# A change to a kernel

A Trainium2 kernel in raw Bass. Each change is traced through the code before it is run; then its result is given, and at the end why.

## The inputs

From the reference program:

~~~python
D_MODEL = 1024
BATCH = 1
SEQ = 256
DEPTH = 2
N_MIXERS = 2
N_GLA_LAYERS = (DEPTH + 1) // 2
N_ATTN_LAYERS = DEPTH // 2
GRID_W = 64
GLA_HEADS = 4
GLA_KEY_DIM = D_MODEL // 2
GLA_VAL_DIM = D_MODEL
GLA_DK = GLA_KEY_DIM // GLA_HEADS
GLA_DV = GLA_VAL_DIM // GLA_HEADS
GLA_GATE_RANK = 16
GLA_GATE_NORMALIZER = 16.0
GLA_CHUNK = 64
GLA_IN_DIM = 2 * GLA_KEY_DIM + 2 * GLA_VAL_DIM + 2 * GLA_GATE_RANK
ATTN_HEAD_DIM = 128
ATTN_Q_HEADS = D_MODEL // ATTN_HEAD_DIM
ATTN_KV_HEADS = 2
ATTN_GROUP = ATTN_Q_HEADS // ATTN_KV_HEADS
ATTN_QKV_DIM = (ATTN_Q_HEADS + 2 * ATTN_KV_HEADS) * ATTN_HEAD_DIM
QUERY_BLOCK = 128
ROPE_THETA = 10000.0
ROPE_PAIRS_PER_AXIS = ATTN_HEAD_DIM // 4
D_FF = 2816
CONV_WIDTH = 3
NORM_EPS = 1e-6
N_A = (DEPTH + 1) // 2
N_B = DEPTH // 2
WIDTH = 3 * D_MODEL // 2
LRU_HEADS = 12
LRU_BLOCK = WIDTH // LRU_HEADS
CONV_A = 4
CONV_B = 3
LRU_C = 8.0
_drawn_inputs = setup_inputs
def setup_inputs(seed=0):
    out = dict(first_inputs(seed))
    for name, value in second_inputs(seed + 1).items():
        if name != "x":
            out[name + "_2"] = value
    return out
def setup_inputs(seed=0):
    import zlib
    import numpy as np
    out = dict(_drawn_inputs(seed))
    spreads = {}
    factors = {'norm_mix': 3.498,
     'norm_ffn': 4.679,
     'gla_norm': 7.648,
     'attn_q_norm': 8.0,
     'attn_k_norm': 8.0,
     'ffn_b_conv': 4.774,
     'norm_g_2': 3.184,
     'a_conv_b_2': 9.587,
     'a_gate_b_2': 33.029,
     'final_g_2': 8.026}
    for name, (base, spread) in spreads.items():
        noise = np.random.default_rng([zlib.crc32(name.encode()), seed]).standard_normal(out[name].shape)
        drawn = base * np.exp(spread * noise) if base else spread * noise
        out[name] = __import__('jax').numpy.asarray(drawn.astype(out[name].dtype))
    for name, factor in factors.items():
        out[name] = (out[name] * factor).astype(out[name].dtype)
    return out
~~~

## The kernel

This version passes the check below. Parts that the changes do not touch are left out, as marked.

~~~python
import math
from contextlib import ExitStack
import numpy as np
import concourse.bass as bass
from concourse import mybir
P = 128
D = 1024
S = 256
T = S // P
KC = D // P
EPS = 1e-6
GLA_HEADS, GLA_DK, GLA_DV, GLA_RANK, CHUNK = 4, 128, 256, 16, 64
GLA_KEYS = GLA_HEADS * GLA_DK
GATE_NORM = 16.0
Q_HEADS, KV_HEADS, HD = 8, 2, 128
GROUP = Q_HEADS // KV_HEADS
D_FF = 2816
WIDTH = 1536
LRU_HEADS = WIDTH // P
# ... lines 20 to 22 left out
RING = 6
FFN_ITERS = D_FF // 256
LRU_ITERS = LRU_HEADS // 2
SC_ITERS = WIDTH // P
U_Q, U_K, U_V, U_G, U_GO = 0, 2, 4, 8, 12
U_FFN = [16, 59]
# ... lines 29 to 32 left out
U_LRU = U_FFN[1] + FFN_UNITS
U_SC = U_LRU + 3 * LRU_ITERS
UNITS = U_SC + 3 * SC_ITERS
def sc_half(u):
    n = u - U_SC
    return n == 3 * SC_ITERS - 1 or (n >= 2 and (n - 2) % 3 == 2)
NORMS = ["mix0", "turn", "ffn0", "mix1", "ffn1", "lru", "sc"]
C_GAMMA = {n: KC * i for i, n in enumerate(NORMS)}
C_FFN = [KC * len(NORMS) + i * 8 * D_FF // P for i in range(2)]
C_GB = C_FFN[1] + 8 * D_FF // P
C_LCONV = C_GB + 2 * GLA_HEADS
C_LGB = C_LCONV + 5 * LRU_HEADS
C_LAM = C_LGB + 2 * LRU_HEADS
C_SCONV = C_LAM + LRU_HEADS
N_PAR = C_SCONV + 3 * SC_ITERS
R_FINAL, R_QN, R_KN = 0, D, D + HD
N_ROW = R_KN + HD
# ... lines 50 to 58 stand in the diff
    return first, full
GEN, FULL = generations()
def lru_plan():
    units, u = {}, U_LRU
    for j in range(LRU_ITERS + 2):
        for kind, e in (("x", j), ("g", j), ("d", j - 2)):
            if 0 <= e < LRU_ITERS:
# ... lines 66 to 69 left out
def up_unit(base, e, k):
    return base + k if e == 0 else base + 3 * e - 1 + k
# ... lines 72 to 83 left out
HI = {n: (1 + KC) * i - (KC if i else 0) for i, n in enumerate(NORMS)}
LO = KC
WARM = 29
N_CONSTS = 2
COPIES = 3
RANKS = COPIES * 2 * GLA_RANK
# ... lines 90 to 95 stand in the diff
    def __init__(self, eng, sem):
        self.eng, self.sem, self.n, self.per, self.i = eng, sem, 0, 0, 0
    def mark(self, ins):
        ins.then_inc(self.sem, 1)
        self.n += 1
    def wait(self):
        self.eng.wait_ge(self.sem, self.n + self.per * self.i)
    def enter(self, per, i):
        self.per, self.i, self.start = per, i, self.n
# ... lines 105 to 107 left out
def two_block_kernel(nc, x_in, stream, par_in, row_in, wr_in, gup_in, gatew_in, rope_in, out):
# ... lines 109 to 111 left out
    with ctx:
        def sem(name):
            return ctx.enter_context(nc.semaphore(name))
        top = (nc.sbuf_base + 63) // 64 * 64
        def put(name, shape, dt=f32, at=None):
            nonlocal top
            offset = top if at is None else at
            if at is None:
                top += (4 * int(np.prod(shape[1:])) + 31) // 32 * 32
            return nc.alloc_sbuf_tensor_at(name, shape, dt, offset=offset)
        raw = put("raw", [P, RAW, UNIT])
# ... lines 123 to 130 stand in the diff
        gup = put("gup", [RANKS, 2, GLA_KEYS], f32r)
        rope = put("rope", [P, T, 2, HD])
        ident = put("ident", [P, P])
        causal = put("causal", [P, T, P])
        chunk_on = put("chunk_on", [P, S])
        power = put("power", [P, 20])
# ... lines 137 to 142 left out
        a_hi = put("a_hi", [P, 2, 2, S], f32r)
        a_lo = put("a_lo", [P, 2, 2, S], f32r)
        stage_at = top
        gatew_at = nc.sbuf_usable_end // 64 * 64 - 4 * LRU_HEADS * 2 * P
        gatew = put("gatew", [P, LRU_HEADS, 2 * P], at=gatew_at)
        def stage(at, end, *buffers):
            made = []
            for name, shape in buffers:
                made.append(put(name, shape, at=at))
                at += (4 * int(np.prod(shape[1:])) + 31) // 32 * 32
            assert at <= end, (buffers[0][0], at - end)
            return made
        sbuf_end = nc.sbuf_usable_end
        v, qT, kT, la = stage(stage_at, sbuf_end, ("v", [P, T, D]), ("qT", [P, GLA_HEADS, S]),
                              ("kT", [P, GLA_HEADS, S]), ("la", [P, 2, GLA_HEADS, S]))
        wr_hi = put("wr_hi", [P, KC, RANKS], f32r, at=stage_at)
        wr_lo = put("wr_lo", [P, KC, RANKS], f32r, at=stage_at + 4 * KC * RANKS)
        gup_raw = put("gup_raw", [RANKS, 2, GLA_KEYS], at=stage_at + 4 * (T * D + 2 * GLA_HEADS * S))
        lt, = stage(xn_at, stage_at, ("lt", [P, 2, GLA_HEADS, S]))
        ep, en, ed, dd, qd, ki, kd, qt, kt = stage(
# ... lines 163 to 169 stand in the diff
            ("pos", [P, T, Q_HEADS]), ("neg", [P, T, Q_HEADS]))
        rtmp, tabs, nb, sm, mx = stage(xn_at + 4 * D, stage_at, ("rtmp", [P, D]), ("tabs", [P, 2, 2, T, HD]),
                                   ("nb", [P, 2, T]), ("sm", [P, 2, T]), ("mx", [P, 2, T]))
        sq = put("sq", [P, D], at=xn_at)
        pt = put("pt", [P, 2, T, S], at=xn_at)
        kn = put("kn", [P, T, KV_HEADS * HD], at=xn_at + 4 * D + 2 * D)
        pm = put("pm", [P, 2, T, S], at=xn_at + 4 * D)
# ... lines 177 to 183 stand in the diff
        consts_loaded, gatew_loaded = sem("consts_loaded"), sem("gatew_loaded")
        rows_loaded = sem("rows_loaded")
        bank_done = sem("bank_done")
# ... lines 187 to 192 left out
        used = sem("used")
        filled = sem("filled")
        ring_free = sem("ring_free")
# ... lines 196 to 212 left out
        taps_ready = sem("taps_ready")
        gate_ready = sem("gate_ready")
        act_ready = sem("act_ready")
        a_hi_ready, a_lo_ready = sem("a_hi_ready"), sem("a_lo_ready")
# ... lines 217 to 222 left out
        probs_ready = sem("probs_ready")
        probs_turned = sem("probs_turned")
        pt_ready = sem("pt_ready")
# ... lines 226 to 232 stand in the diff
        branch_used = sem("branch_used")
        out_ready, out_stored = sem("out_ready"), sem("out_stored")
        act_own, dve_own, pool_own = sem("act_own"), sem("dve_own"), sem("pool_own")
        def turned_at(name, t, kc, n=1):
            if (name, t) == ("turn", 1):
                return ring[:, kc // 4, kc % 4 * P:(kc % 4 + n) * P]
# ... lines 239 to 247 left out
        def _(sp):
# ... lines 249 to 254 left out
            sp.dma_start(par[:, :], par_in).then_inc(consts_loaded, 16)
            sp.dma_start(wr[:, :, :], wr_in.rearrange("p (c n) -> p c n", c=KC)).then_inc(consts_loaded, 16)
# ... lines 257 to 345 left out
        def _(act):
            own = Chain(act, act_own)
            def split(u, i=0, half=False):
                n = UNIT // 2 if half else UNIT
                act.wait_ge(raw_loaded[u % RAW], 16 * (u // RAW + 1) + 16 * (RING // RAW) * i)
# ... lines 351 to 356 stand in the diff
                        act.wait_ge(*((half_added, T * LAYERS.index(name) + t + 1), (acc_free[t], FREED[name]))[half])
                    at = slice(half * 512, (half + 1) * 512)
                    nc.scalar.activation(xn[:, t, at], x[:, t, at], ACT.Square, scale=D ** -0.5,
# ... lines 360 to 373 left out
            def boundary(name):
# ... lines 375 to 378 left out
                nc.scalar.activation(xn[:, 0, 0:512], x[:, 0, 0:512], ACT.Copy, scale=rstd[:, 0:1]).then_inc(xn_front, 1)
# ... lines 380 to 416 left out
            def exps(h):
# ... lines 418 to 420 left out
                nc.scalar.activation(ep[:, :, :], la[:, :, h, :], ACT.Exp, scale=1.0 / GATE_NORM).then_inc(exps_ready, 1)
                nc.scalar.activation(en[:, :, :], la[:, :, h, :], ACT.Exp, scale=-1.0 / GATE_NORM).then_inc(exps_ready, 1)
                nc.scalar.activation(ed[:, :, :], dd[:, :, :], ACT.Exp, scale=1.0 / GATE_NORM).then_inc(exps_ready, 1)
            exps(0)
            split(9)
            act.wait_ge(used, U_V + 4)
            for t in range(T):
                nc.scalar.activation(v[:, t, :], acc[:, t, :], ACT.Copy).then_inc(v_ready, 1)
# ... lines 429 to 433 left out
            act.wait_ge(used, U_G + 4)
            for t in range(T):
                nc.scalar.activation(sg[:, t, :], acc[:, t, :], ACT.Silu).then_inc(sg_ready, 1)
            split(16)
            for t in range(T):
                for h in range(GLA_HEADS):
                    if h % 2 == 0:
                        act.wait_ge(filled, FULL["o"] + 2 * t + h // 2)
                    c = GLA_HEADS * t + h
                    last = nc.scalar.activation(xn[:, t, h * GLA_DV:(h + 1) * GLA_DV], o_of(t, h), ACT.Square, accum_out=stat[:, c:c + 1])
                    own.mark(last) if h < GLA_HEADS - 1 else last.then_inc(sumsq, 1)
            turned0("turn")
# ... lines 446 to 470 stand in the diff
                    for e in (1, 2):
                        step(e, i)
                step(FFN_ITERS - 2)
                step(FFN_ITERS - 1, last=True)
            sums(0, "ffn0")
# ... lines 476 to 485 left out
            act.wait_ge(ring_free, GEN["kv"] + 2)
# ... lines 487 to 490 left out
            for t in range(T):
                if t == 0:
                    act.wait_ge(q_tile, 1)
                else:
                    act.wait_ge(used, U_AQ + 4)
# ... lines 496 to 503 left out
            for h in range(Q_HEADS + 4):
# ... lines 505 to 514 left out
                if h < Q_HEADS:
# ... lines 516 to 518 left out
                    for t in range(T):
                        nc.scalar.activation(pm[:, h % 2, t, :], ring[:, SCORE_BANKS[h % 2], t * S:(t + 1) * S], ACT.Exp,
                                             bias=nb[:, h % 2, t:t + 1], scale=pos[:, t, h:h + 1],
# ... lines 522 to 530 left out
            for j in range(LRU_ITERS + 1):
# ... lines 532 to 552 left out
                if j < LRU_ITERS:
# ... lines 554 to 556 left out
                    for k in range(2):
                        c = C_LCONV + 5 * (2 * j + k)
                        last = nc.scalar.activation(xc[:, k, :], xb[:, k, :], ACT.Identity,
                                                    scale=par[:, c + 3:c + 4], bias=par[:, c + 4:c + 5])
                    last.then_inc(taps_ready, 1)
                if j:
                    for k in range(2):
                        h = 2 * e + k
                        nc.scalar.activation(aa[:, k, :], rg[:, k, :], ACT.Exp, scale=sp8[:, h:h + 1]).then_inc(decay_ready, 1)
# ... lines 566 to 569 left out
                if j < LRU_ITERS:
                    act.wait_ge(used, LRU_UNIT["g", j] + 1)
                    if j:
                        act.wait_ge(gate_free, j)
                    nc.scalar.activation(sgate[:, :, :], ring[:, GATE_BANK, :].rearrange("p (k s) -> p k s", k=2),
                                         ACT.Sigmoid).then_inc(gate_ready, 1)
                for u in plan[1]:
                    split(u)
                if j:
                    act.wait_ge(act_ready, STEP_LRU + e + 1)
                    act.wait_ge(used, LRU_UNIT["d", e - 2] + 1 if e >= 2 else U_LRU)
                    nc.scalar.activation(a_hi[:, e % 2, :, :], actl[:, :, :], ACT.Copy).then_inc(a_hi_ready, 1)
                for u in plan[2]:
                    split(u)
            boundary("sc")
            for u in range(U_SC + 2, U_SC + 4):
# ... lines 586 to 610 stand in the diff
                    sc_step(e, i)
            sc_step(SC_ITERS - 3)
            sc_step(SC_ITERS - 2, splits=1)
            sc_step(SC_ITERS - 1, splits=0)
# ... lines 615 to 617 left out
        def _(dve):
            own = Chain(dve, dve_own)
            def split(u, i=0, half=False):
                n = UNIT // 2 if half else UNIT
                dve.wait_ge(hi_split, u + 1 + RING * i)
                nc.vector.tensor_tensor(w_lo[:, u % RING, 0:n], raw[:, u % RAW, 0:n], w_hi[:, u % RING, 0:n].bitcast(f32),
                                        ALU.subtract).then_inc(lo_split, 1)
            def normed(name, t, half):
                dve.wait_ge(rms_ready, RMS[name] + t + 1)
                at = slice(half * 512, (half + 1) * 512)
                nc.vector.tensor_scalar(xn[:, t, at], x[:, t, at], rstd[:, t:t + 1], None, ALU.mult).then_inc(xn_ready, 1)
            def front(name, t=0, b=0):
                c = C_GAMMA[name] + 4 * b
                dve.wait_ge(x_turned, HALVES * NTH[name] + 2 * t + b + 1)
                nc.vector.tensor_tensor(h_hi[:, 4 * b:4 * b + 4, t * P:(t + 1) * P],
                                        turned_at(name, t, 4 * b, 4).rearrange("p (k s) -> p k s", k=4),
                                        par[:, c:c + 4].unsqueeze(2).to_broadcast([P, 4, P]), ALU.mult).then_inc(h_front, 1)
# ... lines 635 to 659 left out
            def residual(layer, units, t, halves=(0, 1)):
                for half in halves:
                    if (t, half) != (T - 1, 1):
                        dve.wait_ge(bank_done, (2 * T - 1) * (layer - 1) + 2 * t + half + 1)
                    else:
                        dve.wait_ge(used, units)
                    at = slice(half * 512, (half + 1) * 512)
                    nc.vector.tensor_tensor(x[:, t, at], acc[:, t, at], x[:, t, at], ALU.add).then_inc(
                        (half_added, acc_free[t])[half], 1)
            def boundary(layer, units, name):
# ... lines 670 to 675 left out
                if name != "mix1":
                    low(name)
                else:
# ... lines 679 to 684 stand in the diff
                dve.wait_ge(x_loaded[t], 16)
                for half in range(2):
                    normed("mix0", t, half)
# ... lines 688 to 694 left out
            nc.vector.tensor_tensor(copies(wr_lo), wr[:, :, :].unsqueeze(2).to_broadcast([P, KC, COPIES, 2 * GLA_RANK]),
                                    copies(wr_hi).bitcast(f32), ALU.subtract).then_inc(wr_lo_ready, 1)
# ... lines 697 to 701 left out
            own.wait()
            nc.vector.tensor_tensor(rt[lower, :], ring[lower, GEN["rank"] % 4, 0:S], rt[lower, :].bitcast(f32),
                                    ALU.subtract).then_inc(ring_free, 1)
            dve.wait_ge(gup_hi_ready, 1)
            lower = slice(4 * GLA_RANK, RANKS)
            nc.vector.tensor_tensor(gup[lower, :, :], gup_raw[lower, :, :], gup[lower, :, :].bitcast(f32),
                                    ALU.subtract).then_inc(gup_ready, 1)
            def evicted(n):
                if n < 2:
                    dve.wait_ge(used, U_Q + n + 1)
                    nc.vector.tensor_scalar(qT[:, 2 * n:2 * n + 2, :], two(GEN["q"] + n), GLA_DK ** -0.5, None,
                                            ALU.mult).then_inc(ring_free, 1)
# ... lines 714 to 775 left out
            def products(h):
# ... lines 777 to 780 left out
                C = CHUNK
# ... lines 782 to 815 left out
            for t in range(T):
                dve.wait_ge(rms_ready, RMS["gla"] + t + 1)
                for h in range(GLA_HEADS):
                    at = slice(h * GLA_DV, (h + 1) * GLA_DV)
# ... lines 820 to 832 left out
            for half in range(2):
                normed("ffn0", 0, half)
            split(18)
            front("ffn0")
            residual(1, U_GO + 4, 1)
            for half in range(2):
                normed("ffn0", 1, half)
# ... lines 840 to 874 stand in the diff
                    for e in (1, 2):
                        step(e, i)
# ... lines 877 to 883 stand in the diff
                split(u)
            for t in range(T):
                if t == 0:
                    dve.wait_ge(filled, FULL["kv"])
                else:
                    dve.wait_ge(used, U_KV + 2)
                nc.vector.tensor_copy(kv[:, t, :], ring[:, (GEN["kv"] + t) % 4, :]).then_inc(ring_free, 1)
            split(U_AO)
            def rotate(o, a, tmp, heads, n, t, freed=None):
# ... lines 893 to 905 left out
                own.wait()
# ... lines 907 to 909 left out
            nc.vector.tensor_reduce(out=stat[:, 16:16 + NK], in_=sq[:, 0:NK * HD].rearrange("p (g n) -> p g n", g=NK),
                                    axis=AX.X, op=ALU.add).then_inc(head_sumsq, 1)
# ... lines 912 to 914 left out
            for t in range(T):
                scale = rstd[:, 16 + t * KV_HEADS:16 + (t + 1) * KV_HEADS].unsqueeze(2).to_broadcast([P, KV_HEADS, HD])
# ... lines 917 to 921 left out
            for t in range(T):
# ... lines 923 to 934 left out
                if t == 0:
                    split(U_AO + 2)
                    dve.wait_ge(filled, FULL["kT"])
                    nc.vector.tensor_copy(kT2[:, :, :], two(GEN["kT"])).then_inc(ring_free, 1)
            for b in range(4):
                dve.wait_ge(filled, FULL["qT"] + b)
                nc.vector.tensor_copy(qT2[:, 2 * b:2 * b + 2, :], two(GEN["qT"] + b)).then_inc(ring_free, 1)
            for h in range(Q_HEADS + 4):
                if h < Q_HEADS:
# ... lines 944 to 949 left out
                    own.wait()
                    nc.vector.tensor_tensor(nb[:, h % 2, :], mx[:, h % 2, :], neg[:, :, h], ALU.mult).then_inc(nb_ready, 1)
                e = h - 4
                if e >= 0:
                    dve.wait_ge(heads_hi_ready, e + 1)
                    nc.vector.tensor_tensor(h_lo[:, e, :], acc[:, 0, (e % 2) * 512:(e % 2) * 512 + S], h_hi[:, e, :].bitcast(f32),
                                            ALU.subtract).then_inc(o_free, 1)
                e = h - 1
                if 0 <= e < Q_HEADS:
                    dve.wait_ge(exp_ready, 2 * e + 2)
                    own.mark(nc.vector.reciprocal(mx[:, e % 2, :], sm[:, e % 2, :]))
                    own.wait()
                    nc.vector.tensor_tensor(pm[:, e % 2, :, :], pm[:, e % 2, :, :], mx[:, e % 2, :].unsqueeze(2).to_broadcast([P, T, S]),
                                            ALU.mult).then_inc(probs_ready, 1)
# ... lines 964 to 970 stand in the diff
            split(U_LRU + 4)
            for j in range(LRU_ITERS + 1):
                e, plan = j - 1, LRU_AHEAD[j]
                if j:
                    dve.wait_ge(ri_ready, 2 * e + 2)
                    own.wait()
                    dve.wait_ge(conv_ready, e + 1)
                    if e:
                        dve.wait_ge(a_lo_ready, STEP_LRU + e)
                    nc.vector.tensor_tensor(iu[:, :, :], ig[:, :, :], xc[:, :, :], ALU.mult).then_inc(branch_used, 1)
                if j < LRU_ITERS:
                    dve.wait_ge(taps_ready, 2 * STEP_LRU + j + 1)
                    for back in (1, 2, 3):
# ... lines 984 to 990 left out
                        if back < 3:
                            own.wait()
                    last.then_inc(conv_ready, 1)
                if j:
# ... lines 995 to 998 left out
                    own.wait()
                    dve.wait_ge(sqrt_ready, e + 1)
                    own.mark(nc.vector.tensor_tensor(iu[:, :, :], su[:, :, :], iu[:, :, :], ALU.mult))
                    own.wait()
# ... lines 1003 to 1005 left out
                    own.wait()
# ... lines 1007 to 1010 left out
                if j < LRU_ITERS:
                    dve.wait_ge(gate_ready, STEP_LRU + j + 1)
# ... lines 1013 to 1017 left out
                if j:
                    dve.wait_ge(a_hi_ready, STEP_LRU + e + 1)
                    nc.vector.tensor_tensor(a_lo[:, e % 2, :, :], actl[:, :, :], a_hi[:, e % 2, :, :].bitcast(f32),
                                            ALU.subtract).then_inc(a_lo_ready, 1)
                for u in plan[2]:
                    split(u)
# ... lines 1024 to 1060 stand in the diff
            sc_step(SC_ITERS - 3)
            sc_step(SC_ITERS - 2, splits=1)
            sc_step(SC_ITERS - 1, splits=0)
# ... lines 1064 to 1071 left out
        def _(pe):
            PARTS = ((0, 0), (0, 1), (1, 0))
            h_parts, w_parts, a_parts = (h_hi, h_lo), (w_hi, w_lo), (a_hi, a_lo)
            def ready(u, i=0):
                pe.wait_ge(lo_split, u + 1 + RING * i)
            def bank(g, i=0):
                if g >= 4:
                    pe.wait_ge(ring_free, g - 3 + 4 * i)
# ... lines 1080 to 1094 left out
            def has_high(name, t, kc):
                if t == 1 and name == "mix0":
                    if kc % 4 == 0:
                        pe.wait_ge(h_front, 2 + kc // 4)
                elif t == 1:
                    pe.wait_ge(h_hi_ready, HI[name] + 2 + kc)
                elif kc == 0:
                    pe.wait_ge(h_front, FRONT[name] + 1)
                elif kc == 4:
                    pe.wait_ge(h_hi_ready, HI[name] + 1)
            def has_low(name, kc):
                pe.wait_ge(h_lo_ready, LO * NTH[name] + kc + 1)
# ... lines 1107 to 1109 left out
            def first_wide(name, u, b):
                ready(u)
                for kc in range(KC):
                    for t in range(T):
                        has_high(name, t, kc)
                    for f in range(2):
                        for a in range(2):
                            lo = kc * 256 + f * P
                            nc.tensor.matmul(ring[:, b, f * S:(f + 1) * S], w_parts[a][:, u % RING, lo:lo + P], h_hi[:, kc, :],
                                             start=kc == 0 and f == 0 and a == 0, stop=False, skip_group_check=True)
                for kc in range(KC):
                    has_low(name, kc)
# ... lines 1122 to 1127 stand in the diff
                ready(u, i)
                if free is not None:
                    pe.wait_ge(*free)
                if g is not None:
                    bank(g, i)
                slot = u % RING
                for f in range(2):
                    for kc in range(KC):
                        for n, (a, c) in enumerate(PARTS):
                            lo = kc * 256 + f * P
                            last = nc.tensor.matmul(ring[:, b, f * S:(f + 1) * S], w_parts[a][:, slot, lo:lo + P],
                                                    h_parts[c][:, kc, :], start=kc == 0 and n == 0,
                                                    stop=kc == KC - 1 and n == 2, skip_group_check=True)
                last.then_inc(used, 1)
            def tall(u, lhs, kcs, first, end, i=0, layer_ends=False, tiles=range(T)):
# ... lines 1143 to 1154 left out
                if T - 1 in tiles:
                    last.then_inc(used, 1)
# ... lines 1157 to 1175 left out
            def product(u, b, a, c):
                for kc in range(KC):
                    if (u, c) == (U_Q, 1):
                        has_low("mix0", kc)
                    for f in range(2):
                        lo = kc * 256 + f * P
# ... lines 1182 to 1209 left out
            def scores(h):
# ... lines 1211 to 1213 left out
                C = CHUNK
                for t in range(T):
                    lo = t * P
# ... lines 1217 to 1236 left out
            for t in range(T):
                for h in range(GLA_HEADS):
                    if (t, h) == (0, 0):
                        pe.wait_ge(ring_free, GEN["att"] + 2 * GLA_HEADS)
                    at = slice(h * GLA_DV, (h + 1) * GLA_DV)
                    far = (1 - t) * P
                    nc.tensor.matmul(o_of(t, h), qT[:, h, t * P:(t + 1) * P], v[:, t, at], start=True, stop=False,
                                     skip_group_check=True)
# ... lines 1245 to 1250 left out
            for t in range(T):
                for n in range(4):
                    if (t, n) == (0, 2):
                        turn("turn", 1)
                    if (t, n) == (1, 2):
                        turn("ffn0", 0)
                    for kc in (2 * n, 2 * n + 1):
                        has_high("turn", t, kc)
# ... lines 1259 to 1278 stand in the diff
                    for e in (2, 3):
                        up(e, i)
                        down(e - 1, B + 3 * e + 1, i)
                up(FFN_ITERS - 1)
                down(FFN_ITERS - 2, B + FFN_UNITS - 2)
                down(FFN_ITERS - 1, B + FFN_UNITS - 1, end=True)
# ... lines 1285 to 1288 left out
            for t in range(T):
                g = GEN["kv"] + t
                bank(g)
                for rank, parts in enumerate((((0, 0), (0, 1)), ((1, 0),))):
                    for kc in range(KC):
# ... lines 1294 to 1296 left out
                        at = slice(kc % 4 * 512, (kc % 4 + 1) * 512)
                        for a, c in parts:
                            last = nc.tensor.matmul(ring[:, g % 4, :], of_h(a, kc, t), w_parts[c][:, (U_KV + kc // 4) % RING, at],
                                                    start=(rank, kc, c) == (0, 0, 0), stop=rank == 1 and kc == KC - 1,
                                                    skip_group_check=True)
                        if t == T - 1 and rank == 1 and kc == 3:
                            last.then_inc(used, 1)
# ... lines 1304 to 1307 left out
            for t in range(T):
                for n in range(4):
# ... lines 1310 to 1321 left out
                    if (t, n) == (1, 0):
                        pe.wait_ge(roped, T)
                        bank(GEN["kT"])
                        for h in range(KV_HEADS):
                            for tile in range(T):
                                lo = h * S + tile * P
                                last = nc.tensor.transpose(ring[:, GEN["kT"] % 4, lo:lo + P], kr[:, tile, h * HD:(h + 1) * HD], ident[:, :])
                        last.then_inc(filled, 1)
            for t in range(T):
                for h in range(Q_HEADS):
# ... lines 1332 to 1336 left out
                    lo = (h % 2) * S + t * P
# ... lines 1338 to 1340 left out
            for h in range(Q_HEADS + 3):
# ... lines 1342 to 1353 left out
                if 0 <= e < Q_HEADS:
# ... lines 1355 to 1359 left out
                    for t in range(T):
                        for kc in range(T):
                            lo = kc * S + t * P
# ... lines 1363 to 1384 left out
            pe.wait_ge(ring_free, GEN["lru"])
# ... lines 1386 to 1398 left out
            for j in range(LRU_ITERS + 2):
# ... lines 1400 to 1403 left out
                if j == LRU_ITERS - 1:
                    gates(j)
                if j >= 2:
                    e = j - 2
                    pe.wait_ge(a_lo_ready, STEP_LRU + e + 1)
                    tall(LRU_UNIT["d", e], lambda a, kc, t: a_parts[a][:, e % 2, kc, t * P:(t + 1) * P], (0, 1),
# ... lines 1410 to 1424 stand in the diff
                for e in (2, 3):
                    sc_up(e, i)
                    sc_down(e - 1, U_SC + 3 * e + 1, i)
            for e in (SC_ITERS - 2, SC_ITERS - 1):
                sc_up(e)
                sc_down(e - 1, U_SC + 3 * e + 1)
# ... lines 1431 to 1438 left out
def weight_stream(w):
    tile = lambda first, m: list(range(first + m * P, first + (m + 1) * P))
    units = []
# ... lines 1442 to 1448 left out
    def ffn(n):
# ... lines 1450 to 1463 left out
    lru = {}
# ... lines 1465 to 1478 left out
def channel_parameters(w):
    cols = [tiles(w["norm_mix"][0]), np.tile(tiles(w["gla_norm"][0]), (1, GLA_HEADS)), tiles(w["norm_ffn"][0]), tiles(w["norm_mix"][1]), tiles(w["norm_ffn"][1]),
            tiles(w["norm_g_2"][0]), tiles(w["norm_g_2"][1])]
    for n in range(2):
        taps = np.concatenate([w["ffn_w_conv"][n], w["ffn_b_conv"][n][None]])
        taps = taps.reshape(4, 2, D_FF // P, P).transpose(3, 2, 1, 0)
        cols.append(taps.reshape(P, -1))
    cols += [tiles(w["gla_b_gate_f"][0]), tiles(w["gla_b_gate_b"][0])]
    taps = np.concatenate([w["a_conv_w_2"][0], w["a_conv_b_2"][0][None]])
# ... lines 1488 to 1500 left out
def kernel(**inputs):
# ... lines 1502 to 1507 left out
    gate = w["a_gate_w_2"][0].transpose(1, 0, 2).reshape(P, -1)
# ... lines 1509 to 1528 left out
~~~

## The check

Each version is built for the chip and then run in the instruction-level simulator with its race detector on. The run must end, and the outputs must be finite and agree with the reference within bounds. A version can fail by a data race, a semaphore race, a deadlock, NaN or inf, wrong values, a read of memory that it has not written, or a refusal by the build. The simulator fills memory that was never written with NaN and refuses most reads of bytes that still belong to an earlier tile.

## Change 1, to the kernel above

~~~diff
--- before.py
+++ after.py
@@ -50,9 +50,9 @@
 def generations():
     g, f, first, full = 0, 0, {}, {}
     stages = [("rank", 1, 1), ("q", 2, 0), ("k", 2, 0), ("z", 0, 4),
-              ("att", 2 * GLA_HEADS, 2 * GLA_HEADS), ("o", 0, 2 * T), ("ffn0", 2 * FFN_ITERS, 0),
-              ("kv", 2, 1), ("kT", 1, 1), ("qT", 4, 4), ("ffn1", 2 * FFN_ITERS, 0),
-              ("lru", 0, 2 * LRU_ITERS), ("sc", 2 * SC_ITERS, 0)]
+              ("att", 2 * GLA_HEADS, 2 * GLA_HEADS), ("o", 0, 2 * T), ("ffn0", 0, 0),
+              ("kv", 2, 1), ("kT", 1, 1), ("qT", 4, 4), ("ffn1", 0, 0),
+              ("lru", 0, 2 * LRU_ITERS), ("sc", 0, 0)]
     for name, banks, signals in stages:
         first[name], full[name] = g, f + 1
         g, f = g + banks, f + signals
@@ -90,6 +90,8 @@
 STEP_FFN = [0, FFN_ITERS]
 STEP_LRU = 2 * FFN_ITERS
 STEP_SC = STEP_LRU + LRU_ITERS
+SUM_FFN = [0, 2 * FFN_ITERS - 1]
+SUM_SC = 2 * (2 * FFN_ITERS - 1)
 RMS = {"mix0": 0, "gla": 2, "ffn0": 4, "mix1": 6, "k": 8, "q": 9, "ffn1": 11, "lru": 13, "sc": 15, "final": 17}
 SUMS = {"mix0": 0, "gla": 4, "ffn0": 6, "mix1": 10, "ffn1": 14, "lru": 18, "sc": 22, "final": 26}
 class Chain:
@@ -123,8 +125,8 @@
         w_hi = put("w_hi", [P, RING, UNIT], f32r)
         w_lo = put("w_lo", [P, RING, UNIT], f32r)
         x = put("x", [P, T, D])
-        h_hi = put("h_hi", [P, KC, S], f32r)
-        h_lo = put("h_lo", [P, KC, S], f32r)
+        hh = put("hh", [P, KC, 2, S], f32r)
+        h_hi, h_lo = hh[:, :, 0, :], hh[:, :, 1, :]
         par = put("par", [P, N_PAR])
         row = put("row", [P, N_ROW])
         wr = put("wr", [P, KC, 2 * GLA_RANK])
@@ -163,7 +165,8 @@
             xn_at, stage_at, *((n, [P, 2, S]) for n in ("ep", "en", "ed", "dd", "qd", "ki", "kd")),
             ("qt", [P, 2, P]), ("kt", [P, 2, P]))
         sg = put("sg", [P, T, D], at=xn_at + 4 * T * D)
-        cacc, sgl, actf = stage(stage_at, gatew_at, ("cacc", [P, 2, 2, S]), ("sgl", [P, 2, S]), ("actf", [P, 2, S]))
+        cacc, sgl, actf, usum = stage(stage_at, gatew_at, ("cacc", [P, 2, 2, S]), ("sgl", [P, 2, S]), ("actf", [P, 2, S]),
+                                      ("usum", [P, 2, 2, S]))
         qT2, qr, kv, kr, kT2, pos, neg = stage(
             stage_at, sbuf_end, ("qT2", [P, Q_HEADS, S]), ("qr", [P, T, D]), ("kv", [P, T, 2 * KV_HEADS * HD]),
             ("kr", [P, T, KV_HEADS * HD]), ("kT2", [P, KV_HEADS, S]),
@@ -177,7 +180,7 @@
         xc, gg, rg, ig, ug, iu = stage(stage_at, gatew_at, *((n, [P, 2, S]) for n in ("xc", "gg", "rg", "ig", "ug", "iu")))
         xb, sgate, su, aa = stage(xn_at, xn_at + 4 * T * D, *((n, [P, 2, S]) for n in ("xb", "sgate", "su", "aa")))
         yy, actl = ig, iu
-        cgs, pp, ct, sgs, ys, acts = stage(stage_at, gatew_at, *((n, [P, S]) for n in ("cgs", "pp", "ct", "sgs", "ys", "acts")))
+        pp, ct, sgs, ys, acts = stage(stage_at, gatew_at, *((n, [P, S]) for n in ("pp", "ct", "sgs", "ys", "acts")))
         ring = ctx.enter_context(nc.psum_tensor("ring", [P, 4, 512], f32))
         acc = ctx.enter_context(nc.psum_tensor("acc", [P, T, D], f32))
         x_loaded = [sem(f"x_loaded{t}") for t in range(T)]
@@ -226,7 +229,9 @@
         o_ready, o_free = sem("o_ready"), sem("o_free")
         lam_ready, sp4_ready = sem("lam_ready"), sem("sp4_ready")
         ri_ready, tanh_ready, decay_ready, sqrt_ready = (sem(n) for n in ("ri_ready", "tanh_ready", "decay_ready", "sqrt_ready"))
-        cg_ready = sem("cg_ready")
+        cross_ready, summed = sem("cross_ready"), sem("summed")
+        ffn_conv = sem("ffn_conv")
+        pp_ready = sem("pp_ready")
         branch_free = sem("branch_free")
         conv_ready = sem("conv_ready")
         gate_free = sem("gate_free")
@@ -351,6 +356,9 @@
                 if u >= RING:
                     act.wait_ge(used, u - RING + 1 + RING * i)
                 nc.scalar.activation(w_hi[:, u % RING, 0:n], raw[:, u % RAW, 0:n], ACT.Copy).then_inc(hi_split, 1)
+            def crossed(units, k):
+                act.wait_ge(used, units)
+                nc.scalar.activation(usum[:, k, :, :], ring[:, 2 * k:2 * k + 2, S:2 * S], ACT.Copy).then_inc(cross_ready, 1)
             def sums(t, name, halves=(0, 1)):
                 for half in halves:
                     if name != "mix0":
@@ -446,25 +454,31 @@
             split(17)
             turned1("turn")
             def ffn(n):
-                B, G, C, J = U_FFN[n], GEN[f"ffn{n}"], C_FFN[n], STEP_FFN[n]
-                def taps(e, i, k):
-                    act.wait_ge(used, up_unit(B, e, k) + 1 + 6 * i)
+                B, C, J, M = U_FFN[n], C_FFN[n], STEP_FFN[n], SUM_FFN[n]
+                def taps(e, i, k, alone=False):
+                    if alone:
+                        act.wait_ge(used, up_unit(B, e, k) + 1)
+                    else:
+                        act.wait_ge(summed, M + 2 * e + k + 1 + 4 * i)
                     for half in range(2):
                         c = C + 8 * (2 * e + k) + 4 * half + 32 * i
-                        last = nc.scalar.activation(cacc[:, k, half, :], ring[:, (G + 2 * e + k) % 4, half * S:(half + 1) * S],
+                        last = nc.scalar.activation(cacc[:, k, half, :], ring[:, 2, half * S:(half + 1) * S] if alone else usum[:, k, half, :],
                                                     ACT.Identity, scale=par[:, bass.ds(c + 1, 1)], bias=par[:, bass.ds(c + 3, 1)])
                     last.then_inc(taps_ready, 1)
                 def step(e, i=0, last=False):
+                    crossed(up_unit(B, e, 0) + 1 + 6 * i, 0)
+                    split(B + 5 + 3 * e, i)
                     taps(e, i, 0)
-                    split(B + 5 + 3 * e, i)
-                    taps(e, i, 1)
-                    act.wait_ge(ring_free, G + 2 * e + 2 + 4 * i)
+                    if not last:
+                        crossed(up_unit(B, e, 1) + 1 + 6 * i, 1)
+                        split(B + 6 + 3 * e, i)
+                    taps(e, i, 1, alone=last)
+                    act.wait_ge(ffn_conv, 2 * J + 2 * e + 2 + 4 * i)
                     nc.scalar.activation(sgl[:, :, :], cacc[:, :, 1, :], ACT.Silu).then_inc(gate_ready, 1)
                     act.wait_ge(act_ready, J + e + 1 + 2 * i)
                     act.wait_ge(used, B + 3 * e - 1 + 6 * i)
                     nc.scalar.activation(a_hi[:, e % 2, :, :], actf[:, :, :], ACT.Copy).then_inc(a_hi_ready, 1)
                     if not last:
-                        split(B + 6 + 3 * e, i)
                         split(B + 7 + 3 * e, i)
                 step(0)
                 with act.Fori(0, FFN_ITERS // 2 - 1) as i:
@@ -586,25 +600,25 @@
                 split(u)
             split(U_SC + 4, half=True)
             def sc_step(e, i=0, splits=3):
-                act.wait_ge(used, up_unit(U_SC, e, 0) + 1 + 6 * i)
-                nc.scalar.activation(cgs[:, :], ring[:, (GEN["sc"] + 2 * e) % 4, 0:S], ACT.Copy).then_inc(cg_ready, 1)
-                if splits == 0:
-                    ahead(e, i)
-                act.wait_ge(used, up_unit(U_SC, e, 1) + 1 + 6 * i)
-                nc.scalar.activation(sgs[:, :], ring[:, (GEN["sc"] + 2 * e + 1) % 4, S:2 * S], ACT.Silu).then_inc(gate_ready, 1)
-                for k in range(splits):
-                    if k == 1:
-                        ahead(e, i)
-                    split(U_SC + 5 + 3 * e + k, i, half=sc_half(U_SC + 5 + 3 * e + k))
-                if splits == 1:
-                    ahead(e, i)
+                c = C_SCONV + 3 * e + 6 * i
+                crossed(up_unit(U_SC, e, 0) + 1 + 6 * i, 0)
+                if splits:
+                    split(U_SC + 5 + 3 * e, i, half=sc_half(U_SC + 5 + 3 * e))
+                act.wait_ge(pp_ready, e + 1 + 2 * i)
+                nc.scalar.activation(ct[:, :], pp[:, :], ACT.Identity, scale=par[:, bass.ds(c + 2, 1)], bias=0.0).then_inc(taps_ready, 1)
+                if splits:
+                    crossed(up_unit(U_SC, e, 1) + 1 + 6 * i, 1)
+                    act.wait_ge(summed, SUM_SC + 2 * e + 2 + 4 * i)
+                    gate = usum[:, 1, 1, :]
+                else:
+                    act.wait_ge(used, up_unit(U_SC, e, 1) + 1)
+                    gate = ring[:, 2, S:2 * S]
+                nc.scalar.activation(sgs[:, :], gate, ACT.Silu).then_inc(gate_ready, 1)
                 act.wait_ge(act_ready, STEP_SC + e + 1 + 2 * i)
                 act.wait_ge(used, U_SC + 3 * e - 1 + 6 * i)
                 nc.scalar.activation(a_hi[:, e % 2, 0, :], acts[:, :], ACT.Copy).then_inc(a_hi_ready, 1)
-            def ahead(e, i):
-                c = C_SCONV + 3 * e + 6 * i
-                act.wait_ge(ring_free, GEN["sc"] + 2 * e + 1 + 4 * i)
-                nc.scalar.activation(ct[:, :], pp[:, :], ACT.Identity, scale=par[:, bass.ds(c + 2, 1)], bias=0.0).then_inc(taps_ready, 1)
+                for k in range(1, splits):
+                    split(U_SC + 5 + 3 * e + k, i, half=sc_half(U_SC + 5 + 3 * e + k))
             sc_step(0)
             with act.Fori(0, (SC_ITERS - 4) // 2) as i:
                 for e in (1, 2):
@@ -679,6 +693,10 @@
                     for t in range(T):
                         for b in range(2):
                             low_of(name, t, b)
+            def summing(units, k):
+                dve.wait_ge(cross_ready, units)
+                nc.vector.tensor_tensor(usum[:, k, :, :], ring[:, 2 * k:2 * k + 2, 0:S], usum[:, k, :, :],
+                                        ALU.add).then_inc(summed, 1)
             def two(bank):
                 return ring[:, bank % 4, :].rearrange("p (k s) -> p k s", k=2)
             for t in range(T):
@@ -840,35 +858,41 @@
             low("ffn0")
             split(19)
             def ffn(n):
-                B, G, C, J = U_FFN[n], GEN[f"ffn{n}"], C_FFN[n], STEP_FFN[n]
-                def conv(e, i, k):
+                B, C, J, M = U_FFN[n], C_FFN[n], STEP_FFN[n], SUM_FFN[n]
+                def conv(e, i, k, alone=False):
                     dve.wait_ge(taps_ready, 2 * J + 2 * e + k + 1 + 4 * i)
-                    bank = (G + 2 * e + k) % 4
                     for tap, out_at, in_at in ((0, slice(1, S), slice(0, S - 1)), (2, slice(0, S - 1), slice(1, S))):
                         for half in range(2):
                             c = C + 8 * (2 * e + k) + 4 * half + tap + 32 * i
                             lo = half * S
+                            at = ring[:, 2, lo + in_at.start:lo + in_at.stop] if alone else usum[:, k, half, in_at]
                             last = nc.vector.scalar_tensor_tensor(
-                                out=cacc[:, k, half, out_at], in0=ring[:, bank, lo + in_at.start:lo + in_at.stop],
+                                out=cacc[:, k, half, out_at], in0=at,
                                 scalar=par[:, bass.ds(c, 1)], in1=cacc[:, k, half, out_at], op0=ALU.mult, op1=ALU.add)
                             if (tap, half) != (2, 1):
                                 own.mark(last)
                         if tap == 0:
                             own.wait()
-                    last.then_inc(ring_free, 1)
+                    last.then_inc(ffn_conv, 1)
                 def step(e, i=0, last=False):
+                    summing(M + 2 * e + 1 + 4 * i, 0)
+                    split(B + 4 + 3 * e, i)
                     conv(e, i, 0)
-                    split(B + 5 + 3 * e, i)
-                    conv(e, i, 1)
+                    if last:
+                        conv(e, i, 1, alone=True)
+                    else:
+                        summing(M + 2 * e + 2 + 4 * i, 1)
+                        split(B + 5 + 3 * e, i)
+                        conv(e, i, 1)
+                        split(B + 6 + 3 * e, i)
                     dve.wait_ge(gate_ready, J + e + 1 + 2 * i)
                     own.wait()
                     nc.vector.tensor_tensor(actf[:, :, :], cacc[:, :, 0, :], sgl[:, :, :], ALU.mult).then_inc(act_ready, 1)
                     dve.wait_ge(a_hi_ready, J + e + 1 + 2 * i)
                     nc.vector.tensor_tensor(a_lo[:, e % 2, :, :], actf[:, :, :], a_hi[:, e % 2, :, :].bitcast(f32),
                                             ALU.subtract).then_inc(a_lo_ready, 1)
-                    if not last:
-                        split(B + 6 + 3 * e, i)
-                        split(B + 7 + 3 * e, i)
+                    if last:
+                        split(B + 5 + 3 * e, i)
                 step(0)
                 with dve.Fori(0, FFN_ITERS // 2 - 1) as i:
                     own.enter(12, i)
@@ -877,7 +901,6 @@
                 own.leave(FFN_ITERS // 2 - 1)
                 step(FFN_ITERS - 2)
                 step(FFN_ITERS - 1, last=True)
-            split(20)
             ffn(0)
             boundary(2, U_FFN[0] + FFN_UNITS, "mix1")
             for u in range(U_KV + 3, U_KV + 6):
@@ -964,7 +987,6 @@
             for u in range(U_AO + 3, U_AO + 8):
                 split(u)
             boundary(3, U_AO + 4, "ffn1")
-            split(U_FFN[1] + 4)
             ffn(1)
             boundary(4, U_FFN[1] + FFN_UNITS, "lru")
             split(U_LRU + 3)
@@ -1024,37 +1046,41 @@
             boundary(5, U_SC, "sc")
             for u in range(U_SC + 2, U_SC + 4):
                 split(u)
-            split(U_SC + 4, half=True)
             def sc_step(e, i=0, splits=3):
-                g = GEN["sc"] + 2 * e
-                dve.wait_ge(cg_ready, e + 1 + 2 * i)
-                nc.vector.tensor_tensor(pp[:, :], ring[:, g % 4, S:2 * S], cgs[:, :], ALU.mult).then_inc(ring_free, 1)
-                for k in range(splits):
-                    if k == 1:
-                        taps(e, i)
-                    split(U_SC + 5 + 3 * e + k, i, half=sc_half(U_SC + 5 + 3 * e + k))
-                if splits < 2:
-                    taps(e, i)
-                dve.wait_ge(a_hi_ready, STEP_SC + e + 1 + 2 * i)
-                nc.vector.tensor_tensor(a_lo[:, e % 2, 0, :], acts[:, :], a_hi[:, e % 2, 0, :].bitcast(f32),
-                                        ALU.subtract).then_inc(a_lo_ready, 1)
-            def taps(e, i):
-                g = GEN["sc"] + 2 * e
                 c = C_SCONV + 3 * e + 6 * i
+                summing(SUM_SC + 2 * e + 1 + 4 * i, 0)
+                dve.wait_ge(summed, SUM_SC + 2 * e + 1 + 4 * i)
+                nc.vector.tensor_tensor(pp[:, :], usum[:, 0, 0, :], usum[:, 0, 1, :], ALU.mult).then_inc(pp_ready, 1)
+                if splits:
+                    split(U_SC + 4 + 3 * e, i, half=sc_half(U_SC + 4 + 3 * e))
                 dve.wait_ge(taps_ready, 2 * STEP_LRU + LRU_ITERS + e + 1 + 2 * i)
                 own.mark(nc.vector.scalar_tensor_tensor(out=ct[:, 1:S], in0=pp[:, 0:S - 1], scalar=par[:, bass.ds(c + 1, 1)],
                                                         in1=ct[:, 1:S], op0=ALU.mult, op1=ALU.add))
                 own.wait()
                 own.mark(nc.vector.scalar_tensor_tensor(out=ct[:, 2:S], in0=pp[:, 0:S - 2], scalar=par[:, bass.ds(c, 1)],
                                                         in1=ct[:, 2:S], op0=ALU.mult, op1=ALU.add))
+                if splits:
+                    summing(SUM_SC + 2 * e + 2 + 4 * i, 1)
+                    dve.wait_ge(summed, SUM_SC + 2 * e + 2 + 4 * i)
+                    branch = usum[:, 1, 0, :]
+                else:
+                    dve.wait_ge(gate_ready, STEP_SC + e + 1)
+                    branch = ring[:, 2, 0:S]
                 own.wait()
+                own.mark(nc.vector.tensor_tensor(ys[:, :], branch, ct[:, :], ALU.mult))
                 dve.wait_ge(gate_ready, STEP_SC + e + 1 + 2 * i)
-                nc.vector.tensor_tensor(ys[:, :], ring[:, (g + 1) % 4, 0:S], ct[:, :], ALU.mult).then_inc(ring_free, 1)
-                dve.wait_ge(ring_free, g + 2 + 4 * i)
+                own.wait()
                 nc.vector.tensor_tensor(acts[:, :], ys[:, :], sgs[:, :], ALU.mult).then_inc(act_ready, 1)
+                if splits:
+                    split(U_SC + 5 + 3 * e, i, half=sc_half(U_SC + 5 + 3 * e))
+                dve.wait_ge(a_hi_ready, STEP_SC + e + 1 + 2 * i)
+                nc.vector.tensor_tensor(a_lo[:, e % 2, 0, :], acts[:, :], a_hi[:, e % 2, 0, :].bitcast(f32),
+                                        ALU.subtract).then_inc(a_lo_ready, 1)
+                if splits == 3:
+                    split(U_SC + 6 + 3 * e, i, half=sc_half(U_SC + 6 + 3 * e))
             sc_step(0)
             with dve.Fori(0, (SC_ITERS - 4) // 2) as i:
-                own.enter(4, i)
+                own.enter(6, i)
                 for e in (1, 2):
                     sc_step(e, i)
             own.leave((SC_ITERS - 4) // 2)
@@ -1122,6 +1148,35 @@
                     for f in range(2):
                         lo = kc * 256 + f * P
                         last = nc.tensor.matmul(ring[:, b, f * S:(f + 1) * S], w_hi[:, u % RING, lo:lo + P], h_lo[:, kc, :],
+                                                start=False, stop=kc == KC - 1, skip_group_check=True)
+                last.then_inc(used, 1)
+            def merged(u, k, i=0, done=None):
+                ready(u, i)
+                if done is not None:
+                    pe.wait_ge(summed, done)
+                for f in range(2):
+                    for kc in range(KC):
+                        lo = kc * 256 + f * P
+                        nc.tensor.matmul(ring[:, 2 * k + f, :], w_hi[:, u % RING, lo:lo + P], hh[:, kc, :, :],
+                                         start=kc == 0, stop=False, skip_group_check=True)
+                        last = nc.tensor.matmul(ring[:, 2 * k + f, 0:S], w_lo[:, u % RING, lo:lo + P], h_hi[:, kc, :],
+                                                start=False, stop=kc == KC - 1, skip_group_check=True)
+                last.then_inc(used, 1)
+            def first_merged(name, u):
+                ready(u)
+                for kc in range(KC):
+                    for t in range(T):
+                        has_high(name, t, kc)
+                    for f in range(2):
+                        for a in range(2):
+                            lo = kc * 256 + f * P
+                            nc.tensor.matmul(ring[:, f, 0:S], w_parts[a][:, u % RING, lo:lo + P], h_hi[:, kc, :],
+                                             start=kc == 0 and a == 0, stop=kc == KC - 1 and a == 1, skip_group_check=True)
+                for kc in range(KC):
+                    has_low(name, kc)
+                    for f in range(2):
+                        lo = kc * 256 + f * P
+                        last = nc.tensor.matmul(ring[:, f, S:2 * S], w_hi[:, u % RING, lo:lo + P], h_lo[:, kc, :],
                                                 start=False, stop=kc == KC - 1, skip_group_check=True)
                 last.then_inc(used, 1)
             def wide(u, b, i=0, g=None, free=None):
@@ -1259,20 +1314,21 @@
                         has_low_of("turn", t, kc)
                     tall(U_GO + n, of_h, (2 * n, 2 * n + 1), first=n == 0, end=n == 3, layer_ends=n == 3, tiles=(t,))
             def ffn(n):
-                B, G, J = U_FFN[n], GEN[f"ffn{n}"], STEP_FFN[n]
+                B, J, M = U_FFN[n], STEP_FFN[n], SUM_FFN[n]
                 def up(e, i=0):
                     for k in range(2):
-                        g = G + 2 * e + k
-                        wide(up_unit(B, e, k), g % 4, i, g=g)
+                        if (e, k) == (FFN_ITERS - 1, 1):
+                            wide(up_unit(B, e, k), 2, free=(summed, M + 2 * e))
+                        else:
+                            merged(up_unit(B, e, k), k, i, done=M + 2 * e + k - 1 + 4 * i)
                 def down(e, u, i=0, end=False):
                     pe.wait_ge(a_lo_ready, J + e + 1 + 2 * i)
                     tall(u, lambda a, kc, t: a_parts[a][:, e % 2, kc, t * P:(t + 1) * P], (0, 1), (e, i) == (0, 0), end, i, layer_ends=end)
                 if n:
                     turn(f"ffn{n}", 0)
                 turn(f"ffn{n}", 1)
-                bank(G)
-                first_wide(f"ffn{n}", B, G % 4)
-                wide(B + 1, (G + 1) % 4, g=G + 1)
+                first_merged(f"ffn{n}", B)
+                merged(B + 1, 1)
                 up(1)
                 down(0, B + 4)
                 with pe.Fori(0, (FFN_ITERS - 3) // 2) as i:
@@ -1410,15 +1466,17 @@
                          first=e == 0, end=e == LRU_ITERS - 1, layer_ends=e == LRU_ITERS - 1)
             def sc_up(e, i=0):
                 for k in range(2):
-                    g = GEN["sc"] + 2 * e + k
-                    wide(up_unit(U_SC, e, k), g % 4, i, g=g)
+                    if (e, k) == (SC_ITERS - 1, 1):
+                        wide(up_unit(U_SC, e, k), 2, free=(summed, SUM_SC + 2 * e))
+                    else:
+                        merged(up_unit(U_SC, e, k), k, i, done=SUM_SC + 2 * e + k - 1 + 4 * i)
             def sc_down(e, u, i=0, end=False):
                 pe.wait_ge(a_lo_ready, STEP_SC + e + 1 + 2 * i)
                 tall(u, lambda a, kc, t: a_parts[a][:, e % 2, 0, t * P:(t + 1) * P], (0,), (e, i) == (0, 0), end, i, layer_ends=end)
             for t in range(T):
                 turn("sc", t)
-            first_wide("sc", U_SC, GEN["sc"] % 4)
-            wide(U_SC + 1, (GEN["sc"] + 1) % 4)
+            first_merged("sc", U_SC)
+            merged(U_SC + 1, 1)
             sc_up(1)
             sc_down(0, U_SC + 4)
             with pe.Fori(0, (SC_ITERS - 4) // 2) as i:
~~~

### Trace

1. Hunks in order.
 - `generations`: `ffn0`, `ffn1` and `sc` take no ring generations, so `GEN` falls after `o`.
 - New bases `SUM_FFN = [0, 21]` and `SUM_SC = 42`.
 - `h_hi` and `h_lo` become interleaved views of `hh`.
 - `usum` joins the FFN stage; `cgs` leaves the SC stage.
 - Semaphores `cross_ready`, `summed`, `ffn_conv` and `pp_ready` replace `cg_ready`.
 - ACT: `crossed`, and new FFN and SC steps.
 - DVE: `summing`, new steps, three early splits removed, `own.enter(6)`.
 - PE: `merged` and `first_merged` on bank pairs 0-1 and 2-3; the last up unit stays `wide` in bank 2.

2. Generations. Now rank=0, q=1, k=3, att=5, o=13, kv=13, kT=15, qT=16, ffn1=20, lru=20. The frees are 1+2+2+8=13, then 2+1+4, so 20. The FFN conv now increments `ffn_conv` and the SC code no longer frees, so `ring_free` holds 20 at `pe.wait_ge(ring_free, GEN["lru"])`. In `bank`, kv g=13 and 14 wait for 10 and 11, and qT g=16..19 wait for 13..16, which matches frees in the same order. The counts agree.

3. Does kv (banks 1 and 2) overwrite FFN banks still being read, since `ring_free` no longer covers them? The kv operands derive from mix1, hence from `residual`, from the final `down`, from `a_lo_ready`, from `actf`, and from every conv and sum. The same chain protects `lru` after ffn1. Attention banks rotate by two (22 mod 4) while lru stays at bank 0. The definition of `SCORE_BANKS` and the PE waits in `scores` for attention are left out, so that rotation cannot be tested further.

4. Arithmetic of `merged`. At kc=0, `start=kc==0` covers all 512 columns of bank 2k+f. The right columns collect w_hi·h_lo, the left w_hi·h_hi; the `w_lo` matmul adds on 0:S with no start. Summing both halves gives the three products of `wide`. In `first_merged` the start writes only 0:S. The Trainium skill (PSUM) says that a start clears the bits of the whole bank, so the first S:2S matmul overwrites clear bits and later ones add. Its `start=False` is therefore right. Output is one bank and 512 columns, and the moving operand `hh[:, kc, :, :]` is 2x256 contiguous. `merged` marks no stop on S:2S, but the skill says `last_mm` has no observable effect.

5. Bank reuse, FFN. `crossed` reads S:2S of banks 2k and 2k+1 after `used`; `summing` waits `cross_ready`, then reads 0:S. ACT and DVE do not share a bank at once. Counts: (0,0)→M+1, (0,1)→M+2. up(1) waits M+2·1+0-1=M+1 and M+2. In the loop, e=2, i=0 waits M+3 and M+4; e=3, i=2 waits M+13 and M+14, which equal the sums of effective step 6. Last: up(10,0) waits M+19 and the wide waits M+20, the sum of (9,1). FFN total is 10·2+1=21, so M=21 for the second and 42 for SC, as declared.

6. `usum` hazards, FFN. ACT rewrites `usum[:, 0]` at e+1; conv(e) read it, and ACT has already waited `ffn_conv` at 2J+2e+2+4i. DVE's sum is in place with one PSUM input. ACT taps wait `summed`; DVE's conv reads `usum` after `taps_ready`, which ACT issues after waiting `summed`, so DVE's read-after-write is semaphore ordered. The two shifted taps carry three marks per conv, twelve per loop pass, as `own.enter(12, i)` says. `last` on half 1 increments `ffn_conv`, which the Silu needs; half 0 is covered by `own.wait()` before `actf`.

7. FFN last step. `taps(..., alone=True)` waits used B+31 and reads bank 2; `conv` follows `taps_ready`. No other engine is in bank 2. The wide writes halves 0:S and S:2S, matching `ring[:, 2, half * S:...]`.

8. Splits, FFN. ACT still does B+5, 6, 7 per step. DVE does B+4, 5, 6; the removed `split(20)` and `split(U_FFN[1] + 4)` become the first in step 0. e=9 gives 31, 32, 33; e=10 gives 34 then 35, meeting `U_KV + 3` and `U_LRU + 3`. Could that later order starve PE? up(e+1) needs lo units 3e+2 and 3e+3, done in DVE step e-1. down(e) needs 3e+4, done in step e after the first sum. ACT's B+5+3e waits used B+3e, which is up(e,0). B+6 waits up(e,1). B+7 waits down(e-1), which needs only `a_lo` of e-1. DVE's B+4+3e needs ACT's last split of step e-1. Even with a one-slot raw buffer each DVE split precedes the taps it would block. No cycle.

9. SC step. `crossed(...,0)` → `summing` → `dve.wait_ge(summed...)` → `pp` → `pp_ready` → ACT writes `ct` → `taps_ready` → two `scalar_tensor_tensor`s. Then `crossed(...,1)`, sum, Silu, `ys`, `acts`. Rewriting `usum[:, 0]` at e+1 follows the `pp_ready` wait; `usum[:, 1]` and `ct` follow `act_ready`, issued after `own.wait()` on `ys`. `pp` is rewritten after DVE waited `taps_ready` for ACT's read, and its own stt reads are closed by `own.wait()`. `ys` is rewritten after `a_hi_ready`, hence after the `acts` that read it.

10. SC counts. taps base 2·22+6=50 matches the wait. Marks are 3 per step, 6 per pass. PE (1,0) waits 43, and the last wide waits 42+22=64, the sum of (10,1). DVE splits: e=9 does 31, 32, 33; e=10 does 34 and 35; e=11 none. ACT: e=9 does 32, 33, 34; e=10 does 35. `sc_half` gives 4+3e and 35 half width on both engines. At e=11, DVE reads bank 2 only after `gate_ready`, so ACT's read of S:2S is over.

11. SC progress. ACT's trailing split 6+3e waits used U_SC+3e+1 (up(e,1)) and 7+3e waits down(e-1); neither needs the current `a_lo`. DVE's 6+3e at the end of step e feeds up(e+2,1), due later. No cycle.

12. Space and views. `cacc`+`sgl`+`actf`+`usum` = 4096+2048+2048+4096 = 12288 bytes, the same as the six LRU buffers to `gatew_at`. SC buffers end at 5120, below `usum` at 8192. `usum` overlays `qT`, `qr`, `ug` and `iu` at various times, and each `used` wait that admits `crossed` lies behind the normalisation chain of the next layer. `hh` has the old total size; the printed slices and `.bitcast(f32)` suit an AP.

13. Start of each layer: does dropping `bank(G)` expose banks 0-3? For ffn0, PE already waited `ring_free` 13, and the turned data and `o` were consumed to form the ffn0 input. For sc, the LRU reads precede its last `down`, residual and norm. `has_high` inside `first_merged` carries that chain, and `merged(B + 1, 1)` follows on the same queue.

14. Weighing. No printed line yields a fault. The riskiest new access is PE refilling banks 0-1 while ACT and DVE combine them; `pe.wait_ge(summed, done)` closes it with matching counts. What remains is the rotated attention banks against unprinted `SCORE_BANKS`, and builder acceptance of a 2x256 moving view into a flat 512 output. The forecast is that the version passes.

Verdict before the run: it passes the check (chance of passing: 77 in 100).

### Result

The version passed the check.

## Why change 1 passed

A near version deadlocked:

~~~text
DeadlockException: Deadlock detected!
simulate(): machine quiescent with 56 timeline(s) still parked — deadlock:
  core 0 I-2482: parked on SemWait { wait: SyncWait { sync_type: semaphore, id: 167, ant_name: Some("cross_ready"), wait_mode: sem_ge_imm, wait_value: Some(23), wait_reg: None }, receive_overhead_ns: 7 }
  core 0 I-332: parked on SemWait { wait: SyncWait { sync_type: semaphore, id: 122, ant_name: Some("sumsq"), wait_mode: sem_ge_imm, wait_value: Some(19), wait_reg: None }, receive_overhead_ns: 35 }
[cut]
~~~

From that version to this one:

~~~diff
--- before.py
+++ after.py
@@ -91,6 +91,6 @@
 STEP_LRU = 2 * FFN_ITERS
 STEP_SC = STEP_LRU + LRU_ITERS
-SUM_FFN = [0, 2 * FFN_ITERS]
-SUM_SC = 4 * FFN_ITERS
+SUM_FFN = [0, 2 * FFN_ITERS - 1]
+SUM_SC = 2 * (2 * FFN_ITERS - 1)
 RMS = {"mix0": 0, "gla": 2, "ffn0": 4, "mix1": 6, "k": 8, "q": 9, "ffn1": 11, "lru": 13, "sc": 15, "final": 17}
 SUMS = {"mix0": 0, "gla": 4, "ffn0": 6, "mix1": 10, "ffn1": 14, "lru": 18, "sc": 22, "final": 26}
@@ -474,5 +474,5 @@
                         split(B + 6 + 3 * e, i)
                     taps(e, i, 1, alone=last)
-                    act.wait_ge(ffn_conv, M + 2 * e + 2 + 4 * i)
+                    act.wait_ge(ffn_conv, 2 * J + 2 * e + 2 + 4 * i)
                     nc.scalar.activation(sgl[:, :, :], cacc[:, :, 1, :], ACT.Silu).then_inc(gate_ready, 1)
                     act.wait_ge(act_ready, J + e + 1 + 2 * i)
~~~

The riskiest place is the count that paces the three engines over the PSUM bank pairs. In each FFN the last up unit skips the sum: PE calls `wide(up_unit(B, e, k), 2, ...)` and ACT calls `taps(e, i, 1, alone=last)`. So `cross_ready` and `summed` each rise 2 × 11 − 1 = 21 per FFN, not 22. The bases `SUM_FFN = [0, 2 * FFN_ITERS - 1]` and `SUM_SC = 2 * (2 * FFN_ITERS - 1)`, that is 0, 21 and 42, agree with this.

The near version had 22 and 44. In the second FFN, `summing(M + 2 * e + 1 + 4 * i, 0)` then waits for `cross_ready` 23, the value in the message. Only 21 + 1 = 22 increments exist, because before its next `crossed` ACT must pass `taps`, which waits for `summed` 23 while DVE has produced 21. Each waits on the other. The wait on `sumsq` 19 equals `SUMS["lru"]` + 1 and is likely downstream.

`ffn_conv` still rises 22 per FFN, so its wait had to leave `M` for `2 * J`. At 22 the two were equal; with `M` at 21 the old wait would be one short (not run). The rule, that a wait's base must equal the increments already made if the wait is to stand for its own step's increment, comes from the code, and the message confirms it for a base that is too high.

The trace in hindsight. The forecast was right. Step 5 decided it: "FFN total is 10·2+1=21, so M=21 for the second and 42 for SC". Step 6 quoted the matching `ffn_conv` wait, 2J+2e+2+4i, and step 10 recounted SC from 43 to 64. 

Step 3 left the rotated attention banks open because `SCORE_BANKS` is not printed. Step 8 did not have the value of `RAW`. Step 12 rested the overlays of `usum` on a dependency chain that is only partly printed. The pass settles for the simulator that neither the bank rotation nor the 2x256 moving view into a 512-column output breaks the check. It settles nothing for the chip.

To carry over. When one iteration of a repeated stage skips a semaphore increment, recount each semaphore's total per stage and check every later base against its own total. Here `summed` gains 21 and `ffn_conv` 22, so the two cannot share a base.
